# A change to a kernel

A Trainium2 kernel in raw Bass. Each change is traced through the code before it is run; then its result is given, and at the end why.

## The inputs

From the reference program:

~~~python
D_MODEL = 1024
BATCH = 1
SEQ = 256
DEPTH = 1
CHUNK = 64
D_SSM = D_MODEL // 2
SSM_GROUP = 16
N_GROUPS = D_SSM // SSM_GROUP
STATE = 64
N_HEADS = 8
HEAD_DIM = 64
D_ATTN = N_HEADS * HEAD_DIM
D_IN = D_SSM + 3 * D_ATTN
D_FF = 4 * D_MODEL
Q_BLOCK = 128
EPS = 1e-6
DT_MIN = 1e-3
DT_MAX = 1e-1
DEPTH_2 = 2
MLA_HEADS = 8
MLA_NOPE = 64
MLA_ROPE = 32
MLA_V = 64
MLA_Q_RANK = 256
MLA_KV_RANK = 128
NSA_HEADS = 8
NSA_KV_HEADS = 2
NSA_HPG = NSA_HEADS // NSA_KV_HEADS
NSA_HD = 64
NSA_ROT = NSA_HD // 4
L_CMP = 32
S_CMP = 16
CMP_HIDDEN = 128
L_SLC = 64
N_SEL = 16
WINDOW = 512
ROPE_THETA = 500000.0
D_FF_2 = 2816
ALPHA = (2 * DEPTH_2) ** 0.25
BETA = (8 * DEPTH_2) ** -0.25
LN_EPS = 1e-5
RMS_EPS = 1e-6
NEG = -1e30
BIG = 1e30
SPLITS = (MLA_Q_RANK, MLA_KV_RANK, MLA_ROPE, NSA_HEADS * NSA_HD, 6 * NSA_KV_HEADS * NSA_HD, 3 * NSA_HEADS, D_MODEL, D_MODEL)
D_IN_2 = sum(SPLITS)
_drawn_inputs = setup_inputs
def setup_inputs(seed=0):
    out = dict(first_inputs(seed))
    for name, value in second_inputs(seed + 1).items():
        if name != "x":
            out[name + "_2"] = value
    return out
def setup_inputs(seed=0):
    import zlib
    import numpy as np
    out = dict(_drawn_inputs(seed))
    spreads = {}
    factors = {'norm_mix': 5.144,
     'A_re': 64.0,
     'A_im': 3.159,
     'log_dt': 3.368,
     'B_re': 4.492,
     'B_im': 4.495,
     'C_re': 4.512,
     'C_im': 4.514,
     'b_glu': 8.0,
     'b_gate': 8.0,
     'norm_mlp': 3.25,
     'norm_final': 2.691,
     'q_norm_g_2': 8.0,
     'kv_norm_g_2': 8.0,
     'cmp_pe_k_2': 8.0,
     'cmp_k_w1_2': 3.432,
     'cmp_k_b1_2': 37.444,
     'cmp_k_w2_2': 3.366,
     'cmp_pe_v_2': 6.732,
     'cmp_v_b1_2': 8.0}
    for name, (base, spread) in spreads.items():
        noise = np.random.default_rng([zlib.crc32(name.encode()), seed]).standard_normal(out[name].shape)
        drawn = base * np.exp(spread * noise) if base else spread * noise
        out[name] = __import__('jax').numpy.asarray(drawn.astype(out[name].dtype))
    for name, factor in factors.items():
        out[name] = (out[name] * factor).astype(out[name].dtype)
    return out
~~~

## The kernel

This version passes the check below. Parts that the changes do not touch are left out, as marked.

~~~python
from contextlib import ExitStack
import numpy as np
import concourse.bass as bass
from concourse import mybir
F32 = mybir.dt.float32
F32R = mybir.dt.float32r
BF16 = mybir.dt.bfloat16
ALU = mybir.AluOpType
ACT = mybir.ActivationFunctionType
AX = mybir.AxisListType
P = 128
T = 256
NTT = T // P
D = 1024
KD = D // P
DS = 512
KS = DS // P
HEADS = 8
# ... lines 19 to 25 left out
SLAB = 2048
WCOLS = SLAB // KD
# ... lines 28 to 33 left out
Q_RANK, KV_RANK, ROPE_M = 256, 128, 32
# ... lines 35 to 63 left out
SLABS1 = FF1 // (2 * P)
SLABS2 = FF2 // (2 * P)
# ... lines 66 to 87 left out
def plan():
    slabs, used, last = [], [0, 0, 0], [1, 2]
    def oldest():
        return 3 - sum(last)
    def add(what, part, slot=None):
# ... lines 93 to 98 left out
    where = {}
    def mark(name):
        where[name] = len(slabs)
# ... lines 102 to 161 left out
def hybrid_ssm_attention_kernel(nc, a, out):
    slabs, where = plan()
    for n, (_, _, slot, _u) in enumerate(slabs):
# ... lines 165 to 168 left out
    for what, part, slot, _u in slabs:
        total[slot] += num_loads(what, part)
        loads_so_far.append(total[slot])
    with ExitStack() as ctx:
# ... lines 173 to 176 left out
        banks = ctx.enter_context(nc.psum_tensor("bank", [P, 8, 512], F32))
        bank = [banks[:, i, :] for i in range(8)]
        raw = sb("raw", [P, 3, SLAB])
        wh = sb("wh", [P, 3, SLAB], F32R)
        wl = sb("wl", [P, 3, SLAB], F32R)
# ... lines 182 to 185 left out
        uh, ul = u_parts[:, :, 0, :], u_parts[:, :, 1, :]
        bh = sb("bh", [P, KD, T], F32R)
        bl = sb("bl", [P, KD, T], F32R)
# ... lines 189 to 192 left out
        act_out = sb("act_out", [P, 2, T])
        hid = sb("hid", [P, 2, T])
# ... lines 195 to 208 left out
        earlier = sb("earlier", [P, P], BF16)
# ... lines 210 to 226 left out
        used = [sem(f"used{i}") for i in range(3)]
        dve_chain, act_chain, pool_chain = sem("dve_chain"), sem("act_chain"), sem("pool_chain")
        dve_n, act_n, pool_n = [0], [0], [0]
# ... lines 230 to 240 left out
        norm_out = sem("norm_out")
# ... lines 242 to 256 left out
        gate_half, gate_sum = sem("gate_half"), sem("gate_sum")
        up_half_out, up_sum = sem("up_half_out"), sem("up_sum")
        hid_ready = sem("hid_ready")
        tile_done, tile_half = sem("tile_done"), sem("tile_half")
        hid_step = sem("hid_step")
        hid_turned, relu_done = sem("hid_turned"), sem("relu_done")
        lin_free = [sem("lin_free0"), sem("lin_free1")]
        def two(b):
            return b[:, :].rearrange("p (a t) -> p a t", a=2)
        def chain(eng, count, s, ins):
            count[0] += 1
            ins.then_inc(s, 1)
            eng.wait_ge(s, count[0])
        def slab_view(buf, slot, kt, c):
            return buf[:, slot, 0:kt * c].rearrange("p (k c) -> p k c", c=c)
# ... lines 272 to 275 left out
        def slab_loads(what, part, slot):
# ... lines 277 to 299 left out
            if what == "in2":
# ... lines 301 to 303 left out
                if i == 1:
                    n1, n2 = KV_RANK + ROPE_M, 3 * HEADS
# ... lines 306 to 335 left out
        def sp_slab(sp, n, part=None, more=0):
            what, p0, slot, u = slabs[n]
            part = p0 if part is None else part
            if not (isinstance(more, int) and u + more == 0):
                sp.wait_ge(split[slot], more + u)
# ... lines 341 to 350 left out
        def act_round(act, n, more=0):
            what, part, slot, u = slabs[n]
            act.wait_ge(raw_full[slot], more * 16 + 16 * loads_so_far[n])
            if not (isinstance(more, int) and u + more == 0):
                act.wait_ge(used[slot], more + u)
            for src, dst in zip(slab_pieces(raw, n, False), slab_pieces(wh, n, True)):
                ins = act.copy(dst, src)
            ins.then_inc(rounded[slot], 1)
        def dve_split(dve, n, more=0):
            what, part, slot, u = slabs[n]
            dve.wait_ge(rounded[slot], more + u + 1)
            for src, upper, dst in zip(slab_pieces(raw, n, False), slab_pieces(wh, n, True), slab_pieces(wl, n, True)):
                ins = dve.tensor_tensor(dst, src, upper.bitcast(F32), ALU.subtract)
            ins.then_inc(split[slot], 1)
        def act_round_half(act, n, j):
            _w, _p, slot, u = slabs[n]
            if j == 0:
                act.wait_ge(raw_full[slot], 16 * loads_so_far[n])
                act.wait_ge(used[slot], u)
            c = slice(j * SLAB // 2, (j + 1) * SLAB // 2)
            ins = act.copy(wh[:, slot, c], raw[:, slot, c])
            if j == 1:
                ins.then_inc(rounded[slot], 1)
        def dve_split_quarter(dve, n, j):
            _w, _p, slot, u = slabs[n]
# ... lines 376 to 379 left out
            ins = dve.tensor_tensor(wl[:, slot, c], raw[:, slot, c], wh[:, slot, c].bitcast(F32), ALU.subtract)
            if j == 3:
                ins.then_inc(split[slot], 1)
        def pe_slab(pe, n, more=0):
            slot, u = slabs[n][2:]
            pe.wait_ge(split[slot], more + u + 1)
            return slot
        def mm3(pe, o, wa, wb, xa, xb, start, stop, swap=False):
            for n, (w, x) in enumerate(((wa, xa), (wa, xb), (wb, xa))):
                if swap:
                    w, x = x, w
                mm = pe.matmul(o, w, x, start=start and n == 0, stop=stop and n == 2, skip_group_check=True)
            return mm
# ... lines 393 to 398 left out
        def rows_part(pe, slot, b0, xh, xl, k0, tt, half):
            t = slice(tt * P, (tt + 1) * P)
            for k in range(2):
                mm = mm3(pe, two(bank[b0 + 2 * tt + half]), xh[:, k0 + k, t], xl[:, k0 + k, t],
                         feats(slab_view(wh, slot, 2, D)[:, k, :], half), feats(slab_view(wl, slot, 2, D)[:, k, :], half), False, False)
            return mm
        def rows_pe(pe, slot, b0, xh, xl, k0, j):
# ... lines 406 to 409 left out
            mm.then_inc(used[slot], 1)
        def rows_two(pe, b0, j, wait_a, wait_b):
# ... lines 412 to 419 left out
            mm.then_inc(used[slot_a], 1)
# ... lines 421 to 423 left out
            rows_part(pe, slot_b, b0, *b, 1, 1).then_inc(used[slot_b], 1)
        def ffn_pe(pe, n0, iters, has_up, ih0, j):
            per = 3 if has_up else 2
            net = net_index(j)
            def up_half(n, more, b, by_tile=False, turn=None):
                slot = pe_slab(pe, n, more)
                def upper(f, k):
                    return pe.matmul(two(bank[b + f]), slab_view(wh, slot, KD, WCOLS)[:, k, f * P:(f + 1) * P],
                                     u_parts[:, k, :, :], start=k == 0, stop=False, skip_group_check=True)
                def lower(f, k):
                    return pe.matmul(bank[b + f][:, 0:T], slab_view(wl, slot, KD, WCOLS)[:, k, f * P:(f + 1) * P], uh[:, k, :],
                                     start=False, stop=k == KD - 1, skip_group_check=True)
                for f in range(2):
                    for k in range(KD):
                        upper(f, k)
                    for k in range(KD):
                        mm = lower(f, k)
                    if by_tile and f == 0:
                        mm.then_inc(tile_done, 1)
                    if turn is not None and f == 0:
                        turn_product(turn)
                mm.then_inc(used[slot], 1)
            def turn_product(b):
                pe.wait_ge(hid_step, 2 * ih0 + 1)
                for f in range(2):
                    for tt in range(NTT):
# ... lines 450 to 459 stand in the diff
                rows_pe(pe, slot, 0, hh, hl, 0, j)
            def last_hidden(n, i, xh, xl):
                slot = pe_slab(pe, n)
                pe.wait_ge(hid_ready, i + ih0 + 1)
# ... lines 464 to 473 stand in the diff
                pe.wait_ge(res_copy_act, 4)
                gate(n1, b=6, turn=5)
            down(n1 + 1, 0)
            if has_up:
                up_half(n1 + 2, 0, 6)
            with pe.Fori(2, iters - 1, 1) as i:
                gate(n1, i - 1, i)
                down(n1 + 1, i - 1, i - 1)
# ... lines 482 to 488 stand in the diff
                     lambda: last_hidden(n1 + per, iters - 1, bh, bl))
        def ffn_split(eng, do, n0, iters, has_up, epilogue, opening, then=None):
# ... lines 491 to 498 stand in the diff
            def turn(i, more, at):
                step(at, "gate", i, more)
                step(at + 1, "down", i - 1, more)
                if has_up:
                    step(at + 2, "up", i, more)
            opening()
            with eng.Fori(2, iters - 2, 1) as i:
                turn(i, i - 1, n1)
            turn(iters - 2, 0, n1 + per * (iters - 3))
            last = n1 + per * (iters - 2)
            do(eng, last + 2)
            epilogue("gate", last, iters - 1, 0)
            if last + 3 < len(slabs):
                do(eng, last + 3)
            if then is not None:
                then("gate", iters - 1)
            if has_up:
                epilogue("up", last + 1, iters - 1, 0)
                if last + 4 < len(slabs):
                    do(eng, last + 4)
            epilogue("down", last + per - 1, iters - 2, 0)
            epilogue("down", last + per, iters - 1, 0)
        def net_index(j):
            return 0 if j == 2 else gated_net(j) + 1
        def gated_net(j):
            return 2 * ((j - 3) // 3) + (j - 3) % 3 // 2
        gate_z, up_z = gates[:, 0:2, :], gates[:, 2:4, :]
        def halves(b):
            return [banks[:, b:b + 2, h * T:(h + 1) * T] for h in range(2)]
        def seed(act, j, b0, scale, tt):
            if b0 == 4:
                act.wait_ge(bank_zero, (j - 1) // 3 + 1)
            else:
                act.wait_ge(norm_out, parts_count(j - 1, 1, 1))
            if j == 2:
                act.wait_ge(res_copy_act, 4)
            for half in range(2):
                ins = act.activation(two(bank[b0 + 2 * tt + half]), feats(res_tok[:, tt, :], half), ACT.Copy, scale=scale)
            ins.then_inc(seeded, 1)
        def ffn_act_engine(act, n0, iters, has_up, ih0, j, scale):
            net = net_index(j)
            def epilogue(what, n, i, more):
                if what == "down":
# ... lines 542 to 551 stand in the diff
                    act.copy(up_z, halves(6)[1]).then_inc(up_half_out, 1)
                    return
                if not (isinstance(i, int) and i == 0):
                    act.wait_ge(hid_ready, i + ih0)
                b = 6 if isinstance(i, int) and i == 1 and not has_up else 4
                act.copy(gate_z, halves(b)[1]).then_inc(gate_half, 1)
            def silu(what, i):
                if what == "gate" and has_up:
                    act.wait_ge(gate_sum, i + (ih0 - net))
                    act.activation(act_out[:, :, :], gate_z, ACT.Silu).then_inc(ffn_act, 1)
            def first_step(n, function, s):
                wait_used(act, n)
                act.activation(act_out[:, :, :], two(bank[4]), function).then_inc(s, 1)
            def round_product(b):
                act.wait_ge(hid_turned, net + 1)
                act.copy(hh[:, :, :], two(bank[b])).then_inc(hid_step, 1)
            def opening_gated():
# ... lines 569 to 574 left out
                epilogue("gate", n0 + 2, 1, 0)
                seed(act, j, 0, scale, 1)
                silu("gate", 1)
# ... lines 578 to 580 left out
            def opening_plain():
                act_round(act, n0 + 2)
                first_step(n0, ACT.Relu, relu_done)
                for tt in range(NTT):
                    seed(act, j, 0, scale, tt)
                round_product(5)
                epilogue("gate", n0 + 1, 1, 0)
                act_round(act, n0 + 3)
                act_round(act, n0 + 4)
            ffn_split(act, act_round, n0, iters, has_up, epilogue, opening_gated if has_up else opening_plain, then=silu)
# ... lines 591 to 596 stand in the diff
                    dve.tensor_tensor(gate_z, gate_z, halves(b)[0], ALU.add).then_inc(gate_sum, 1)
                    if has_up or not (isinstance(i, int) and i == iters - 1):
                        return
                if has_up and what == "down":
                    return
                if not has_up and what == "down":
                    i = i + 1
                    if isinstance(i, int) and i >= iters - 1:
                        return
# ... lines 606 to 612 stand in the diff
                    dve.tensor_tensor(bl[:, 0, :], hid[:, 0, :], bh[:, 0, :].bitcast(F32), ALU.subtract)
                    dve.wait_ge(up_half_out, i + (ih0 - SLABS1 + 1 - net))
                    dve.tensor_tensor(up_z[:, 1, :], up_z[:, 1, :], bank[7][:, 0:T], ALU.add).then_inc(up_sum, 1)
                    dve.wait_ge(up_sum, i + (ih0 - SLABS1 + 1 - net))
                    dve.tensor_tensor(hid[:, 1, :], act_out[:, 1, :], up_z[:, 1, :], ALU.mult).then_inc(hid_step, 1)
                    dve.wait_ge(hid_step, 2 * i + (2 * ih0 + 1))
                    dve.tensor_copy(bh[:, 1, :], hid[:, 1, :]).then_inc(hid_step, 1)
                    dve.wait_ge(hid_step, 2 * i + (2 * ih0 + 2))
                    dve.tensor_tensor(bl[:, 1, :], hid[:, 1, :], bh[:, 1, :].bitcast(F32), ALU.subtract).then_inc(hid_ready, 1)
                    return
                if has_up:
                    dve.wait_ge(up_half_out, i + (ih0 - SLABS1 + 1 - net))
                    dve.tensor_tensor(up_z, up_z, halves(6)[0], ALU.add).then_inc(up_sum, 1)
                    dve.wait_ge(up_sum, i + (ih0 - SLABS1 + 1 - net))
                    dve.wait_ge(ffn_act, i + (ih0 - SLABS1 + 1))
                    dve.tensor_tensor(hid[:, :, :], act_out[:, :, :], up_z, ALU.mult).then_inc(hid_step, 1)
                else:
                    if what == "down":
                        slot, u = slabs[n][2:]
                        dve.wait_ge(used[slot], more + u + 1)
                    dve.wait_ge(gate_sum, i + (ih0 - net))
                    dve.scalar_tensor_tensor(out=hid[:, :, :], in0=gate_z, scalar=0.0, in1=gate_z,
                                             op0=ALU.max, op1=ALU.mult).then_inc(hid_step, 1)
                dve.wait_ge(hid_step, 2 * i + (2 * ih0 + 1))
                last = isinstance(i, int) and i == iters - 1
                xh, xl = (bh[:, 0:2, :], bl[:, 0:2, :]) if last else (hh[:, :, :], hl[:, :, :])
                dve.tensor_copy(xh, hid[:, :, :]).then_inc(hid_step, 1)
                dve.wait_ge(hid_step, 2 * i + (2 * ih0 + 2))
                dve.tensor_tensor(xl, hid[:, :, :], xh.bitcast(F32), ALU.subtract).then_inc(hid_ready, 1)
            def lower_product(b):
                dve.wait_ge(hid_step, 2 * ih0 + 2)
                dve.tensor_tensor(hl[:, :, :], two(bank[b]), hh[:, :, :].bitcast(F32), ALU.subtract).then_inc(hid_ready, 1)
            def opening_gated():
                dve_split(dve, n0 + 3)
# ... lines 647 to 653 stand in the diff
                dve_split(dve, n0 + 5)
                epilogue("up", n0 + 4, 1, 0)
                dve_split(dve, n0 + 6)
            def opening_plain():
                dve.wait_ge(relu_done, 1)
                dve.tensor_tensor(hid[:, :, :], act_out[:, :, :], act_out[:, :, :], ALU.mult).then_inc(hid_step, 1)
                dve_split(dve, n0 + 2)
                lower_product(5)
                epilogue("gate", n0 + 1, 1, 0)
# ... lines 663 to 665 left out
            ffn_split(dve, dve_split, n0, iters, has_up, epilogue, opening_gated if has_up else opening_plain)
        BIG = ["mix1", "mlp1", "final1"] + [(w, l) for l in range(LAYERS) for w in ("fa", "mix", "fb")]
        BIG = {name: j for j, name in enumerate(BIG)}
# ... lines 669 to 684 left out
        LAST_SLAB = [None, where["out1"] + 3, where["ffn1"] + 2 * SLABS1 - 1]
        for l in range(LAYERS):
            LAST_SLAB += [where[("fa", l)] + 3 * SLABS2 - 1, where[("out2", l)] + 3, where[("fb", l)] + 3 * SLABS2 - 1]
        def out_count(j, tt, half):
            return 4 * (j - 1) + 2 * tt + half + 1
        def parts_count(j, tt, half):
            return KD + out_count(j, tt, half)
# ... lines 692 to 699 left out
        def big_act(act, j, next_round, eps):
            def round_half(tt):
                c = slice(tt * P, (tt + 1) * P)
                for half in range(2):
                    act.wait_ge(turned, 2 + out_count(j, tt, half))
                    act.copy(uh[:, 4 * half:4 * half + 4, c],
                             bank[2 * tt + half].rearrange("p (k t) -> p k t", k=4)).then_inc(norm_h, 1)
            act.activation(affine[:, 0, 1:2], quarter[:, 1:2], ACT.Sqrt)
            for tt in range(NTT):
# ... lines 709 to 713 left out
                if j == 1:
                    for half in range(2):
                        act.wait_ge(tok_out, out_count(j, tt, half))
                        act.copy(res_tok[:, tt, half * 512:(half + 1) * 512], z_sums(j, tt, half)).then_inc(res_copy_act, 1)
# ... lines 718 to 726 left out
        def big_stats(dve, j, rms, tt):
            link = lambda ins: chain(dve, dve_n, dve_chain, ins)
            link(half_stats(dve, j, tt, 1))
            ins = dve.bn_aggr(moments[:, tt, :], bn6[:, tt, :, :])
            if rms:
# ... lines 732 to 735 left out
        def big_out(dve, j, rms, tt):
            link = lambda ins: chain(dve, dve_n, dve_chain, ins)
            if not rms:
                dve.wait_ge(tok_stats, 2 * j + tt + 1)
            for half in range(2):
                c = slice(half * 512, (half + 1) * 512)
                if not rms:
                    link(dve.scalar_tensor_tensor(out=y_tok[:, tt, c], in0=z_sums(j, tt, half), scalar=moments[:, tt, 0:1],
                                                  in1=gain_t[:, c], op0=ALU.subtract, op1=ALU.mult))
# ... lines 745 to 747 left out
                if rms:
# ... lines 749 to 751 left out
                    ins = dve.scalar_tensor_tensor(out=res_tok[:, tt, c], in0=y_tok[:, tt, c], scalar=affine[:, tt, 0:1],
                                                   in1=bias_t[:, c], op0=ALU.mult, op1=ALU.add)
                ins.then_inc(tok_out, 1)
        def big_lower(dve, j, tt):
            c = slice(tt * P, (tt + 1) * P)
            for half in range(2):
                k = slice(4 * half, 4 * half + 4)
# ... lines 759 to 765 stand in the diff
                big_stats(dve, j, rms, tt)
                big_out(dve, j, rms, tt)
# ... lines 768 to 774 stand in the diff
                v = scaled_tile(k)
                chain(dve, dve_n, dve_chain, dve.tensor_copy(uh[:, k, :], v))
                dve.tensor_tensor(ul[:, k, :], v, uh[:, k, :].bitcast(F32), ALU.subtract).then_inc(norm_out, 1)
        def gain_loads(sp, j):
            g, b = {1: ("norm_mlp", None), 2: ("norm_final", None)}.get(j, ({3: "ln_f1", 4: "ln_mix", 5: "ln_f2"}[3 + j % 3],) * 2)
            if b is None:
                src = a[g] if j == 2 else a[g][0]
                sp.dma_start(gain_t, src.rearrange("(o d) -> o d", o=1).to_broadcast([P, D])).then_inc(gain_in, 16)
# ... lines 783 to 802 left out
        def norm_act(act, idx, tb, kt, scale, y, o_h, meanwhile=None):
            act.wait_ge(var_done, idx + 1)
            act.activation(rstd[:, :], bank[6][:, T:2 * T], ACT.Sqrt, scale=scale, bias=quarter[:, 1:2]).then_inc(root_done, 1)
            if meanwhile is not None:
                meanwhile()
            for k in range(kt):
                act.wait_ge(scaled, tb + k + 1)
                act.copy(o_h(k), y(k)).then_inc(small_h, 1)
        def norm_dve(dve, idx, tb, kt, gain, y, o_h, o_l):
            dve.wait_ge(root_done, idx + 1)
            chain(dve, dve_n, dve_chain, dve.reciprocal(rstd[:, :], rstd[:, :]))
            for k in range(kt + 2):
# ... lines 815 to 817 left out
                if k >= 2:
                    dve.wait_ge(small_h, tb + k - 1)
                    dve.tensor_tensor(o_l(k - 2), y(k - 2), o_h(k - 2).bitcast(F32), ALU.subtract).then_inc(small_out, 1)
# ... lines 821 to 824 left out
        tile_u = lambda k: uh[:, k, :]
        tile_l = lambda k: ul[:, k, :]
# ... lines 827 to 832 left out
        rows_in = flat(act_out)
# ... lines 834 to 837 left out
        c_nat = [flat(hid).rearrange("p (i a s) -> p i a s", i=4, a=2), flat(stat).rearrange("p (i a s) -> p i a s", i=4, a=2)]
# ... lines 839 to 864 left out
        def used_by(n):
            return slabs[n][2], slabs[n][3] + 1
        def wait_used(eng, n):
            slot, c = used_by(n)
            eng.wait_ge(used[slot], c)
        def lin_pe(pe, n, b, ready=None, kt=KD, c=WCOLS, tiles=2, xa=tile_u, xb=tile_l, inc=True):
            slot = pe_slab(pe, n)
            order = [(f, k) for f in range(tiles) for k in range(kt)]
            if ready is not None:
                order.sort(key=lambda x: x[1])
            for f, k in order:
                if ready is not None and f == 0:
                    ready(k)
                mm = mm3(pe, bank[b + f // 2][:, (f % 2) * T:(f % 2 + 1) * T],
                         slab_view(wh, slot, kt, c)[:, k, f * P:(f + 1) * P],
                         slab_view(wl, slot, kt, c)[:, k, f * P:(f + 1) * P],
                         xa(k), xb(k), k == 0 and (f % 2 == 0 or ready is None), k == kt - 1)
# ... lines 882 to 900 stand in the diff
                f, k = divmod(q, KD)
                mm = mm3(pe, bank[b][:, f * T:(f + 1) * T],
                         slab_view(wh, slot, KD, WCOLS)[:, k, f * P:(f + 1) * P],
                         slab_view(wl, slot, KD, WCOLS)[:, k, f * P:(f + 1) * P],
                         uh[:, k, :], ul[:, k, :], q == 0, k == KD - 1)
            if j == 3:
                mm.then_inc(used[slot], 1)
        def lin_tokens(pe, n, b, c0, width, c, kt=KD, at=0, xa=uh, xb=ul):
            slot = slabs[n][2]
            for tt in range(NTT):
                for k in range(kt):
                    mm = mm3(pe, bank[b][:, at + tt * width:at + (tt + 1) * width],
                             xa[:, k, tt * P:(tt + 1) * P], xb[:, k, tt * P:(tt + 1) * P],
                             slab_view(wh, slot, kt, c)[:, k, c0:c0 + width],
                             slab_view(wl, slot, kt, c)[:, k, c0:c0 + width], k == 0, k == kt - 1)
            return mm
        N_IN1, N_GATE1, N_GLU, N_UP1, N_OUT1, N_FFN1 = (where[w] for w in ("in1", "gate1", "glu", "up1", "out1", "ffn1"))
# ... lines 918 to 937 left out
        def b1_sp(sp):
            for tt in range(NTT):
                sp.dma_start(res_tok[:, tt, :], a["x"][0].rearrange("(a p) d -> p a d", p=P)[:, tt, :]).then_inc(x_in[tt], 16)
            for n in range(N_FFN1):
# ... lines 942 to 954 left out
            n0 = N_FFN1
# ... lines 956 to 959 left out
            with sp.Fori(1, SLABS1, 1) as i:
# ... lines 961 to 964 left out
            sp_slab(sp, n0 + 2 * SLABS1 - 1)
        def pool_consts(pool):
            def link(ins):
                chain(pool, pool_n, pool_chain, ins)
# ... lines 969 to 1003 left out
        def start_vectors(eng, names):
            for name in names:
# ... lines 1006 to 1011 left out
                eng.dma_start(rows_in[r0:r0 + src.shape[0], 0:P], src).then_inc(vec_in, 16)
# ... lines 1013 to 1054 left out
        def b1_dve_params(dve):
# ... lines 1056 to 1063 left out
            dve.tensor_tensor(col(FRAC), col(TURNS), col(WHOLE), ALU.subtract).then_inc(prep_dve, 1)
# ... lines 1065 to 1139 left out
        def dve_phase(dve, i):
# ... lines 1141 to 1143 left out
            dve.tensor_tensor(s, s, c, ALU.subtract).then_inc(ph_ready, 1)
# ... lines 1145 to 1176 left out
        def dve_state(dve, s):
# ... lines 1178 to 1187 left out
            dve.tensor_tensor(hid[:, :, :], two(bank[s % 2]), sin2, ALU.mult).then_inc(bu_free, 1)
# ... lines 1189 to 1198 left out
            dve.tensor_tensor(p[:, 2:4, :], act_out[:, :, :], sin2, ALU.mult).then_inc(prod_done, 1)
# ... lines 1200 to 1255 left out
        def act_o(act, j):
            act.wait_ge(av_done, 2 * j + 2)
            act.copy(bh[:, KS + j, :], bank[6][:, 0:T]).then_inc(o_half, 1)
        def dve_o(dve, j):
            dve.wait_ge(o_half, j + 1)
            dve.tensor_tensor(bl[:, KS + j, :], bank[6][:, 0:T], bh[:, KS + j, :].bitcast(F32), ALU.subtract).then_inc(o_taken, 1)
        def pe_slab1(pe, g, half=None):
# ... lines 1263 to 1268 left out
            if g == 0:
                lin_pe(pe, n, b, lambda k: pe.wait_ge(norm_out, k + 1))
# ... lines 1271 to 1279 left out
            if half != 0:
                mm.then_inc(used[slot], 1)
# ... lines 1282 to 1401 left out
        def act_up(act, n0, r, q):
            p = q // 2
            if q % 2:
                for f in range(2):
                    k = 4 * p + 2 * f
                    act.wait_ge(merged_sum, 4 * r + 2 * p + f + 1)
                    act.copy(uh[:, k:k + 2, :], merged[:, k:k + 2, :]).then_inc(merged_h, 1)
# ... lines 1409 to 1415 left out
        def dve_merge(dve, r, p, read):
# ... lines 1417 to 1420 left out
            for f, k in enumerate(two_tiles):
                dve.wait_ge(merged_h, 4 * r + 2 * p + f + 1)
                dve.tensor_tensor(ul[:, k, :], merged[:, k, :], uh[:, k, :].bitcast(F32), ALU.subtract).then_inc(merged_l, 1)
# ... lines 1424 to 1428 left out
        def act_evict(act, g):
            wait_used(act, N_IN1 + g)
            b = bank[4 + g % 2]
            if g < 2:
                act.copy(us[:, 2 * g:2 * g + 2, :], two(b)).then_inc(lin_free[g % 2], 1)
            elif g < 8:
                o = (qT[:, 2 * (g - 2):2 * (g - 2) + 2, :] if g < 4 else kT[:, 2 * (g - 4):2 * (g - 4) + 2, :] if g < 6
                     else v_tok[:, :, (g - 6) * WCOLS:(g - 5) * WCOLS])
                act.activation(o, two(b), ACT.Copy, scale=SCALE_N if g < 4 else 1.0).then_inc(lin_free[g % 2], 1)
# ... lines 1438 to 1442 left out
        def b1_act(act):
# ... lines 1444 to 1457 left out
            for half in range(2):
                c = slice(half * SLAB // 2, (half + 1) * SLAB // 2)
                act.copy(wh[:, 0, c], raw[:, 0, c]).then_inc((first_half, rounded[0])[half], 1)
            act.wait_ge(prep_dve, 2)
            for k in range(KD):
                act.wait_ge(turned, k // 4 + 1)
                if k >= 4:
                    act.wait_ge(norm_out, k - 3)
# ... lines 1466 to 1538 left out
            for i in range(2):
                link(act.activation(us[:, 2 * i:2 * i + 2, :], us[:, 2 * i:2 * i + 2, :], ACT.Gelu_apprx_tanh))
                act.copy(bh[:, 2 * i:2 * i + 2, :], us[:, 2 * i:2 * i + 2, :]).then_inc(gelu_h, 1)
# ... lines 1542 to 1549 left out
            for i in range(2):
                act.wait_ge(glu_y, i + 1)
                act.copy(bh[:, 2 * i:2 * i + 2, :], us[:, 2 * i:2 * i + 2, :]).then_inc(glu_h, 1)
# ... lines 1553 to 1562 left out
            ffn_act_engine(act, N_FFN1, SLABS1, False, 0, 2, 0.5)
            big_act(act, 2, N_FFN1 + 2 * SLABS1 + 1, 1)
        def b1_dve(dve):
            link = lambda ins: chain(dve, dve_n, dve_chain, ins)
# ... lines 1567 to 1569 left out
            dve.tensor_tensor(wl[:, 0, c], raw[:, 0, c], wh[:, 0, c].bitcast(F32), ALU.subtract).then_inc(split[0], 1)
# ... lines 1571 to 1621 left out
            for i in range(2):
                dve.wait_ge(gelu_h, i + 1)
                dve.tensor_tensor(bl[:, 2 * i:2 * i + 2, :], us[:, 2 * i:2 * i + 2, :], bh[:, 2 * i:2 * i + 2, :].bitcast(F32),
                                  ALU.subtract).then_inc(gelu_l, 1)
# ... lines 1626 to 1634 left out
            for i in range(2):
                dve.wait_ge(glu_h, i + 1)
                dve.tensor_tensor(bl[:, 2 * i:2 * i + 2, :], us[:, 2 * i:2 * i + 2, :], bh[:, 2 * i:2 * i + 2, :].bitcast(F32),
                                  ALU.subtract).then_inc(glu_l, 1)
# ... lines 1639 to 1641 left out
            dve_gate(dve, N_UP1 + 3, 2, "A", 0, gated)
            dve_merge(dve, 0, 0, 3)
            dve_split(dve, N_OUT1 + 1)
            dve_gate(dve, N_UP1 + 4, 0, "A", 1, gated)
            dve_merge(dve, 0, 1, 4)
            for q in range(4):
                if q < 3:
# ... lines 1649 to 1655 stand in the diff
        kc, vc, ks, kw = (shared[:, 1024 + i * T:1024 + (i + 1) * T] for i in range(4))
        ksw = shared[:, 1024 + 2 * T:1024 + 4 * T].rearrange("p (a t) -> p a t", a=2)
        vsw = shared[:, 2048:2560].rearrange("p (w a d) -> p a w d", w=2, a=NTT)
        vs, vw = (shared[:, 2048 + i * T:2048 + (i + 1) * T].rearrange("p (a d) -> p a d", a=NTT) for i in range(2))
        vm = shared[:, 2560:3584].rearrange("p (a d) -> p a d", a=NTT)
        qm, km = sq, tmp
        cq = small[:, 0:512].rearrange("p (k t) -> p k t", k=2)
# ... lines 1663 to 1675 left out
        probs = [flat(hid)[:, 0:ATT], flat(act_out)[:, 0:ATT], late[:, 0:ATT], late[:, ATT:2 * ATT]]
        probs_t = [flat(stat)[:, 0:ATT], small[:, 768:768 + ATT], late[:, 2 * ATT:3 * ATT], late[:, 3 * ATT:4 * ATT]]
        p_cmp_t = small[0:N_CMP, 1344:3392]
        x_f = [flat(act_out)[:, 0:480], flat(hid)[:, 0:480]]
        x_halves = [[flat(t_)[:, 512 * i:512 * i + 480] for t_ in (bh, bl)] for i in range(2)]
# ... lines 1681 to 1703 left out
        def b2_ffn_sp(sp, l, tag):
# ... lines 1705 to 1707 left out
            with sp.Fori(1, SLABS2 - 1, 1) as i:
# ... lines 1709 to 1714 left out
            for n in range(3 * SLABS2 - 4, 3 * SLABS2):
                sp_slab(sp, n0 + n)
        def b2_sp(sp, l):
# ... lines 1718 to 1721 left out
            for n in range(where[("in2", l)], where[("fb", l)]):
                if n == where[("out2", l)]:
# ... lines 1724 to 1726 left out
            b2_ffn_sp(sp, l, "fb")
# ... lines 1728 to 1758 left out
        def pe_values(pe, l, p):
            pair = [unit(p, e) for e in range(2)]
            w = pair[0][4]
            first = w is None or w == 1
# ... lines 1763 to 1777 left out
                for e in range(2):
                    h = pair[e][3]
                    pe.matmul(o[e][:, 0:T], vcc[:, e * HD:(e + 1) * HD], p_cmp_t[:, h * T:(h + 1) * T], start=False, stop=True,
                              skip_group_check=True).then_inc(o_done, 1)
        def out_group(p):
            return p if p < HEADS // 2 else HEADS // 2 + (p - HEADS // 2) // 2
        def b2_pe(pe, l):
# ... lines 1785 to 1791 stand in the diff
                if i == 1:
                    pe.wait_ge(v_read, l + 1)
                elif i == 2:
                    pe.wait_ge(norm_in, norms[("q", l)][1] + 2)
                elif i >= 3:
                    pe.wait_ge(lin2[i % 2], 8 * l + (i - 1) // 2)
                slot = slabs[n][2]
                if i != 1:
                    lin_pe(pe, n, b)
                else:
                    pe_slab(pe, n)
                    c = KV_RANK + ROPE_M + 3 * HEADS
                    for k in range(KD):
                        mm3(pe, bank[b][:, 0:T], slab_view(wh, slot, KD, c)[:, k, 0:P], slab_view(wl, slot, KD, c)[:, k, 0:P],
                            uh[:, k, :], ul[:, k, :], k == 0, k == KD - 1)
                    for k in range(KD):
                        mm = mm3(pe, bank[b][0:56, T:2 * T], slab_view(wh, slot, KD, c)[:, k, P:c],
                                 slab_view(wl, slot, KD, c)[:, k, P:c], uh[:, k, :], ul[:, k, :], k == 0, k == KD - 1)
                    mm.then_inc(used[slot], 1)
# ... lines 1811 to 1825 left out
            slot = pe_slab(pe, n)
            for k in range(2):
                pe.wait_ge(small_out, qt + k + 1)
            for h in range(HEADS):
                for k in range(2):
                    mm = mm3(pe, bank[h // 2][0:QK_M, (h % 2) * T:(h % 2 + 1) * T],
                             slab_view(wh, slot, 2, HEADS * QK_M)[:, k, h * QK_M:(h + 1) * QK_M],
                             slab_view(wl, slot, 2, HEADS * QK_M)[:, k, h * QK_M:(h + 1) * QK_M],
                             hh[:, k, :], hl[:, k, :], k == 0, k == 1)
            mm.then_inc(used[slot], 1)
            pe_perm(pe, l, 3)
            pe.wait_ge(small_out, vt + 1)
            def cmp_hidden(i):
                n = where[("cmp", l)] + i
                slot = pe_slab(pe, n)
                pe.wait_ge(x_l, 2 * l + i + 1)
                xh, xl = (t_.rearrange("p (s c) -> p s c", s=16) for t_ in x_halves[i])
                for k in range(16):
                    mm = mm3(pe, bank[6 + i][0:2 * N_CMP, 0:P], slab_view(wh, slot, 16, P)[:, k, :], slab_view(wl, slot, 16, P)[:, k, :],
                             xh[:, k, :], xl[:, k, :], k == 0, k == 15, swap=True)
                mm.then_inc(used[slot], 1)
# ... lines 1847 to 1858 left out
            slot = pe_slab(pe, n)
            wk = lambda w_: slab_view(w_, slot, 1, 2 * HEADS * HD)[:, 0, :].rearrange("p (h c) -> p h c", h=HEADS)
            for tt in range(NTT):
                pe.wait_ge(lin2[tt], 8 * l + 3)
                c = slice(tt * P, (tt + 1) * P)
                mm = mm3(pe, bank[4 + tt][:, :], ckh[:, c], ckl[:, c], wk(wh)[:, :, HD:], wk(wl)[:, :, HD:], True, True)
            mm.then_inc(tok_done, 1)
            cmp_turn(1)
            for h in range(HEADS):
                if h % 2 == 0:
                    pe.wait_ge(m_sined, 4 * l + h // 2 + 1)
                mm = mm3(pe, bank[h // 2][0:HD, (h % 2) * T:(h % 2 + 1) * T], wk(wh)[:, h, 0:HD], wk(wl)[:, h, 0:HD], ckh[:, :], ckl[:, :],
                         True, True)
            mm.then_inc(used[slot], 1)
# ... lines 1873 to 1944 left out
        def act_turned(act, l, p, e):
# ... lines 1946 to 1949 left out
            act.copy(probs_t[2 * (p % 2) + e], bank[2 + e][:, 0:ATT]).then_inc(t_taken, 1)
# ... lines 1951 to 1963 left out
        def act_gates(act, l, i):
            wait_used(act, where[("gate2", l)] + i)
            act.activation(gates[:, 2 * i:2 * i + 2, :], two(bank[4 + i % 2]), ACT.Tanh, scale=0.5).then_inc(lin2[i % 2], 1)
        def b2_act(act, l):
            link = lambda ins: chain(act, act_n, act_chain, ins)
            nj = BIG[("fa", l)]
# ... lines 1970 to 1974 left out
            act.copy(vsw, bank[5].rearrange("p (a w d) -> p a w d", a=NTT, w=2)).then_inc(v_read, 1)
            for i in range(6):
# ... lines 1977 to 1985 left out
                if i == 0:
                    act.copy(cq, two(b)).then_inc(norm_in, 2)
                    idx, tb = norms[("q", l)]
                    norm_squares(act, tb, 2, lambda k: cq[:, k, :])
                elif i == 1:
                    act.copy(ckv, b[:, 0:T]).then_inc(norm_in, 1)
                    act.activation(gn_f, b[32:56, T:2 * T], ACT.Tanh, scale=0.5).then_inc(gn_in, 1)
                    act.copy(kpe, b[0:ROPE_M, T:2 * T]).then_inc(lin2[1], 1)
# ... lines 1994 to 1996 left out
                elif i in (2, 3):
                    act.activation(rope_raw[r % 2], two(b), ACT.Copy, scale=SCALE_N).then_inc(lin2[i % 2], 1)
# ... lines 1999 to 2001 left out
                elif i == 4:
                    act.copy(rope_raw[r % 2][:, 0, :], b[:, 0:T])
                    act.copy(vc, b[:, T:2 * T]).then_inc(lin2[0], 2)
                else:
                    act.copy(rope_raw[r % 2], two(b)).then_inc(lin2[1], 1)
# ... lines 2007 to 2011 left out
            act.wait_ge(tok_out, out_count(nj, 1, 1))
            for b in range(4):
                act.activation(qm[0:QK_M, 2 * b:2 * b + 2, :], two(bank[b])[0:QK_M], ACT.Copy, scale=SCALE_M).then_inc(m_read, 1)
            for i in range(2):
# ... lines 2016 to 2018 left out
                act.copy(ctok[i], bank[6 + i][0:2 * N_CMP, 0:P]).then_inc(ctok_in, 1)
            act_round(act, where[("ukv", l)] + 2)
            act.wait_ge(tok_done, l + 1)
            for tt in range(NTT):
                act.copy(vm[:, tt, :], bank[4 + tt][:, :]).then_inc(lin2[tt], 1)
# ... lines 2024 to 2028 left out
            for b in range(4):
                act.copy(km[0:HD, 2 * b:2 * b + 2, :], two(bank[b])[0:HD]).then_inc(km_k, 1)
# ... lines 2031 to 2035 left out
            for s in range(NP + 2):
# ... lines 2037 to 2046 left out
                if s >= 2 and group_ends(s - 2):
                    act.wait_ge(o_done, NU * l + 2 * (s - 1))
                    act.copy(bh[:, out_group(s - 2), :], bank[6][:, 0:T]).then_inc(o2_half, 1)
# ... lines 2050 to 2067 left out
        def dve_rope(dve, l, r):
# ... lines 2069 to 2074 left out
            dve.tensor_tensor(rope_tmp[:, 0:w, :], two(bank[7])[:, 0:w, :], bc(sin_n), ALU.mult).then_inc(bank7_free, 1)
# ... lines 2076 to 2097 left out
        def b2_dve(dve, l):
            link = lambda ins: chain(dve, dve_n, dve_chain, ins)
            TT = lambda o, x, y, op: link(dve.tensor_tensor(o, x, y, op))
            nj = BIG[("fa", l)]
            ffn_dve_engine(dve, where[("fa", l)], SLABS2, True, SLABS1 + 2 * l * SLABS2, nj)
            n0 = where[("in2", l)]
            big_dve(dve, nj, False, n0 + 1)
            dve_split(dve, n0 + 2)
            for i in range(7):
# ... lines 2107 to 2121 left out
                if i >= 5:
# ... lines 2123 to 2128 left out
                    dve.tensor_tensor(x_halves[c][1], x_f[c], x_halves[c][0].bitcast(F32), ALU.subtract).then_inc(x_l, 1)
# ... lines 2130 to 2133 left out
            for b in range(4):
                dve.wait_ge(m_perm, 4 * l + b + 1)
                dve.tensor_tensor(m_sin[r, 2 * b:2 * b + 2, :], two(bank[b])[r], bc(sin_m, r), ALU.mult).then_inc(m_sined, 1)
# ... lines 2137 to 2166 left out
            dve.tensor_tensor(s3, s3, bc3(c_sums[:, 0, :]), ALU.subtract).then_inc(cs_shift, 1)
# ... lines 2168 to 2174 left out
            for s in range(NP + 2):
# ... lines 2176 to 2187 left out
                if s >= 2 and group_ends(s - 2):
                    dve.wait_ge(o2_half, 8 * l + out_group(s - 2) + 1)
                    dve.tensor_tensor(bl[:, out_group(s - 2), :], bank[6][:, 0:T], bh[:, out_group(s - 2), :].bitcast(F32),
                                      ALU.subtract).then_inc(o2_taken, 1)
            for b in range(2):
                dve.wait_ge(lin2[b], 8 * (l + 1))
            for q in range(4):
                dve_split(dve, where[("proj", l)] + q + 2)
                dve_up(dve, where[("proj", l)], l + 1, q)
# ... lines 2197 to 2206 stand in the diff
            dve.wait_ge(gain_in, gains_loaded(J_LAST))
            for tt in range(NTT):
                half_stats(dve, J_LAST, tt, 0)
                big_stats(dve, J_LAST, False, tt)
                dve.wait_ge(tok_stats, 2 * J_LAST + tt + 1)
                for half in range(2):
                    dve.scalar_tensor_tensor(out=feats(y_tok[:, tt, :], half), in0=two(z_sums(J_LAST, tt, half)),
                                             scalar=moments[:, tt, 0:1], in1=feats(gain_t, half), op0=ALU.subtract, op1=ALU.mult)
# ... lines 2215 to 2275 left out
~~~

## The check

Each version is built for the chip and then run in the instruction-level simulator with its race detector on. The run must end, and the outputs must be finite and agree with the reference within bounds. A version can fail by a data race, a semaphore race, a deadlock, NaN or inf, wrong values, a read of memory that it has not written, or a refusal by the build. The simulator fills memory that was never written with NaN and refuses most reads of bytes that still belong to an earlier tile.

## Change 1, to the kernel above

~~~diff
--- before.py
+++ after.py
@@ -450,10 +450,10 @@
                         mm = pe.matmul(bank[b][:, f * T + tt * P:f * T + (tt + 1) * P], hid[:, tt, f * P:(f + 1) * P],
                                        ident[:, :], is_transpose=True, start=f + tt == 0, stop=True, skip_group_check=True)
                 mm.then_inc(hid_turned, 1)
-            def gate(n, more=0, i=None, b=4, turn=None):
+            def gate(n, more=0, i=None, b=4, turn=None, by_tile=False):
                 if i is not None:
                     pe.wait_ge(gate_sum, i + (ih0 - net - 1))
-                up_half(n, more, b, turn=turn)
+                up_half(n, more, b, by_tile, turn)
             def down(n, i, more=0):
                 slot = pe_slab(pe, n, more)
                 pe.wait_ge(hid_ready, i + ih0 + 1)
@@ -464,10 +464,9 @@
                 return slot, xh, xl, 0
             if not has_up:
                 pe.wait_ge(res_copy_act, 2)
-            first_tokens(pe, n0, 4, j - 1)
+            first_tokens(pe, (n0, n0 + 1) if has_up else (n0,), (4, 5), j - 1)
             n1 = n0 + (2 if has_up else 1)
             if has_up:
-                first_tokens(pe, n0 + 1, 6)
                 pe.wait_ge(ffn_act, ih0 - SLABS1 + 1)
                 gate(n1, turn=7)
             else:
@@ -482,7 +481,7 @@
                 if has_up:
                     up_half(n1 + 2, i - 1, 6)
             n1 += per * (iters - 2)
-            gate(n1, 0, iters - 1)
+            gate(n1, 0, iters - 1, by_tile=not has_up)
             if has_up:
                 up_half(n1 + 1, 0, 6, by_tile=True)
             rows_two(pe, 0, j, lambda: last_hidden(n1 + per - 1, iters - 2, hh, hl),
@@ -491,8 +490,10 @@
             per = 3 if has_up else 2
             n1 = n0 + per - 1
             def step(n, what, i, more=0):
+                if has_up:
+                    do(eng, n + 2, more)
                 epilogue(what, n, i, more)
-                if n + 2 < len(slabs):
+                if not has_up:
                     do(eng, n + 2, more)
                 if then is not None:
                     then(what, i)
@@ -542,10 +543,17 @@
                     return
                 slot, u = slabs[n][2:]
                 if what == "up" and isinstance(i, int) and i == iters - 1:
-                    act.wait_ge(tile_done, gated_net(j) + 1)
+                    act.wait_ge(tile_done, net + 1)
                     act.copy(up_z[:, 0, :], bank[6][:, T:2 * T]).then_inc(tile_half, 1)
                     act.wait_ge(used[slot], more + u + 1)
                     act.copy(up_z[:, 1, :], bank[7][:, T:2 * T]).then_inc(up_half_out, 1)
+                    return
+                if not has_up and isinstance(i, int) and i == iters - 1:
+                    act.wait_ge(hid_ready, i + ih0)
+                    act.wait_ge(tile_done, net + 1)
+                    act.copy(gate_z[:, 0, :], bank[4][:, T:2 * T]).then_inc(tile_half, 1)
+                    act.wait_ge(used[slot], more + u + 1)
+                    act.copy(gate_z[:, 1, :], bank[5][:, T:2 * T]).then_inc(gate_half, 1)
                     return
                 act.wait_ge(used[slot], more + u + 1)
                 if what == "up":
@@ -591,6 +599,35 @@
         def ffn_dve_engine(dve, n0, iters, has_up, ih0, j):
             net = net_index(j)
             def epilogue(what, n, i, more):
+                if what == "gate" and not has_up and isinstance(i, int) and i == iters - 1:
+                    link = lambda ins: chain(dve, dve_n, dve_chain, ins)
+                    for f in range(2):
+                        if f == 0:
+                            dve.wait_ge(tile_half, net + 1)
+                        else:
+                            dve.wait_ge(gate_half, i + (ih0 - net))
+                        ins = dve.tensor_tensor(gate_z[:, f, :], gate_z[:, f, :], bank[4 + f][:, 0:T], ALU.add)
+                        if f == 1:
+                            ins.then_inc(gate_sum, 1)
+                            dve.wait_ge(gate_sum, i + (ih0 - net))
+                        else:
+                            link(ins)
+                        ins = dve.scalar_tensor_tensor(out=hid[:, f, :], in0=gate_z[:, f, :], scalar=0.0, in1=gate_z[:, f, :],
+                                                       op0=ALU.max, op1=ALU.mult)
+                        if f == 1:
+                            ins.then_inc(hid_step, 1)
+                            dve.wait_ge(hid_step, 2 * i + (2 * ih0 + 1))
+                        else:
+                            link(ins)
+                        ins = dve.tensor_copy(bh[:, f, :], hid[:, f, :])
+                        if f == 1:
+                            ins.then_inc(hid_step, 1)
+                            dve.wait_ge(hid_step, 2 * i + (2 * ih0 + 2))
+                        else:
+                            link(ins)
+                        ins = dve.tensor_tensor(bl[:, f, :], hid[:, f, :], bh[:, f, :].bitcast(F32), ALU.subtract)
+                    ins.then_inc(hid_ready, 1)
+                    return
                 if what == "gate":
                     dve.wait_ge(gate_half, i + (ih0 - net))
                     b = 6 if isinstance(i, int) and i == 1 and not has_up else 4
@@ -606,7 +643,7 @@
                 if has_up and isinstance(i, int) and i == iters - 1:
                     link = lambda ins: chain(dve, dve_n, dve_chain, ins)
                     dve.wait_ge(ffn_act, i + (ih0 - SLABS1 + 1))
-                    dve.wait_ge(tile_half, gated_net(j) + 1)
+                    dve.wait_ge(tile_half, net + 1)
                     link(dve.tensor_tensor(up_z[:, 0, :], up_z[:, 0, :], bank[6][:, 0:T], ALU.add))
                     link(dve.tensor_tensor(hid[:, 0, :], act_out[:, 0, :], up_z[:, 0, :], ALU.mult))
                     link(dve.tensor_copy(bh[:, 0, :], hid[:, 0, :]))
@@ -647,7 +684,7 @@
                 dve_split(dve, n0 + 2)
                 wait_used(dve, n0 + 1)
                 dve.wait_ge(ffn_act, ih0 - SLABS1 + 1)
-                dve.tensor_tensor(hid[:, :, :], act_out[:, :, :], two(bank[6]), ALU.mult).then_inc(hid_step, 1)
+                dve.tensor_tensor(hid[:, :, :], act_out[:, :, :], two(bank[5]), ALU.mult).then_inc(hid_step, 1)
                 lower_product(7)
                 dve_split(dve, n0 + 4)
                 epilogue("gate", n0 + 2, 1, 0)
@@ -759,7 +796,7 @@
                 dve.wait_ge(norm_h, out_count(j, tt, half))
                 dve.tensor_tensor(ul[:, k, c], bank[2 * tt + half].rearrange("p (k t) -> p k t", k=4),
                                   uh[:, k, c].bitcast(F32), ALU.subtract).then_inc(norm_out, 1)
-        def big_dve(dve, j, rms, next_split):
+        def big_dve(dve, j, rms, next_split, split_first=False):
             dve.wait_ge(gain_in, gains_loaded(j))
             half_stats(dve, j, 0, 0)
             for tt in range(NTT):
@@ -768,7 +805,8 @@
                 if tt == 0:
                     half_stats(dve, j, 1, 0)
                 big_lower(dve, j, tt)
-            dve_split(dve, next_split)
+                if tt == (0 if split_first else 1):
+                    dve_split(dve, next_split)
         def start_parts(dve):
             for k in range(KD):
                 dve.wait_ge(norm_v, k + 1)
@@ -882,19 +920,21 @@
             if inc:
                 mm.then_inc(used[slot], 1)
             return mm
-        def first_tokens(pe, n, b, j=None):
-            slot = pe_slab(pe, n)
-            w, v = slab_view(wh, slot, KD, WCOLS), slab_view(wl, slot, KD, WCOLS)
+        def first_tokens(pe, ns, bs, j):
             for tt in range(NTT):
                 c = slice(tt * P, (tt + 1) * P)
-                if tt == 1 and j is not None:
+                if tt == 1:
                     turn_half(pe, j, 1)
-                for k in range(KD):
-                    if k % 4 == 0 and j is not None:
-                        pe.wait_ge(norm_out, parts_count(j, tt, k // 4))
-                    mm = mm3(pe, bank[b][:, tt * WCOLS:(tt + 1) * WCOLS], uh[:, k, c], ul[:, k, c], w[:, k, :], v[:, k, :],
-                             k == 0, k == KD - 1)
-            mm.then_inc(used[slot], 1)
+                for n, b in zip(ns, bs):
+                    slot = pe_slab(pe, n)
+                    w, v = slab_view(wh, slot, KD, WCOLS), slab_view(wl, slot, KD, WCOLS)
+                    for k in range(KD):
+                        if k % 4 == 0:
+                            pe.wait_ge(norm_out, parts_count(j, tt, k // 4))
+                        mm = mm3(pe, bank[b][:, tt * WCOLS:(tt + 1) * WCOLS], uh[:, k, c], ul[:, k, c], w[:, k, :], v[:, k, :],
+                                 k == 0, k == KD - 1)
+                    if tt == 1:
+                        mm.then_inc(used[slot], 1)
         def lin_quarter(pe, n, b, j):
             slot = slabs[n][2]
             for q in range(4 * j, 4 * j + 4):
@@ -1649,7 +1689,7 @@
                     dve_split(dve, N_OUT1 + q + 2)
             big_dve(dve, 1, True, N_OUT1 + 5)
             ffn_dve_engine(dve, N_FFN1, SLABS1, False, 0, 2)
-            big_dve(dve, 2, True, N_FFN1 + 2 * SLABS1 + 1)
+            big_dve(dve, 2, True, N_FFN1 + 2 * SLABS1 + 1, True)
         cos_n, sin_n, cos_m, sin_m = (tables[:, i * T:(i + 1) * T] for i in range(4))
         perm_n, perm_m = tables[:, 4 * T:4 * T + P], tables[:, 4 * T + P:4 * T + 2 * P]
         q_n = shared[:, 0:1024].rearrange("p (h t) -> p h t", h=HPG)
@@ -1785,7 +1825,7 @@
             nj = BIG[("fa", l)]
             ffn_pe(pe, where[("fa", l)], SLABS2, True, SLABS1 + 2 * l * SLABS2, nj)
             n0 = where[("in2", l)]
-            first_tokens(pe, n0, 5, nj)
+            first_tokens(pe, (n0,), (5,), nj)
             for i in range(6):
                 n = n0 + 1 + i
                 b = 4 + i % 2
@@ -2197,10 +2237,10 @@
             for q in range(4):
                 if q < 3:
                     dve_split(dve, where[("out2", l)] + q + 2)
-            big_dve(dve, nj + 1, False, where[("out2", l)] + 5)
+            big_dve(dve, nj + 1, False, where[("out2", l)] + 5, True)
             ffn_dve_engine(dve, where[("fb", l)], SLABS2, True, SLABS1 + (2 * l + 1) * SLABS2, nj + 2)
             if l < LAYERS - 1:
-                big_dve(dve, nj + 2, False, where[("fb", l)] + 3 * SLABS2 + 1)
+                big_dve(dve, nj + 2, False, where[("fb", l)] + 3 * SLABS2 + 1, True)
         J_LAST = 8
         def dve_output(dve):
             link = lambda ins: chain(dve, dve_n, dve_chain, ins)
~~~

### Trace

1. Hunks in order.
 - `gate` takes `by_tile` and passes it to `up_half`, which raises `tile_done`.
 - `ffn_pe` makes one `first_tokens` call: slabs n0, n0+1 into banks 4, 5 when gated (was 4, 6), n0 into bank 4 when plain.
 - The last plain gate gets `by_tile=not has_up`.
 - `step`: gated nets run `do` before `epilogue`.
 - ACT epilogue: the tile target becomes net+1, and the last plain gate is copied in two halves from banks 4, 5.
 - DVE epilogue: a new branch for that gate, on `gate_z`, `hid`, `bh`, `bl`; `tile_half` target net+1.
 - DVE `opening_gated` reads bank 5.
 - `big_dve` gets `split_first`.
 - `first_tokens` loops token halves outside and slabs inside.
 - Callers: True for j=2, nj+1, nj+2; the in2 call becomes one-element tuples.

2. Semaphore targets of `tile_done`. The plain net (net 0) now adds the first increment, by `mm.then_inc(tile_done, 1)` after f=0. Each gated net adds one from `up_half(n1 + 1, 0, 6, by_tile=True)`. Since `net_index` is `gated_net(j) + 1`, the first gated net has net=1 and waits for 2; the next waits for 3. `tile_half` has one increment per net from ACT and the same targets. Counts agree.

3. Last plain gate, PE and ACT. PE enters after `pe.wait_ge(gate_sum, i + (ih0 - net - 1))`, so banks 4 and 5 have been read for the previous iteration. f=0 writes bank 4 only, then `tile_done` reaches 1. ACT waits `hid_ready, i + ih0`, so DVE has consumed the old `gate_z`, then reads bank 4 while PE writes bank 5. These are distinct banks, and the Trainium skill's PSUM page confines collisions to one bank and quadrant. Bank 5 is read only after `used[slot]`.

4. Same gate, DVE. It waits `tile_half` 1 before touching `gate_z[:, 0, :]` and bank 4, so ACT is finished there. While DVE reads bank 4, ACT may read bank 5. For f=1 it waits `gate_half, i + 0`; ACT gives one increment per gate, so increment i is the second-half copy. Sum, max-multiply and round at f=0 are each followed by a `link` wait. At f=1 they carry `gate_sum`, `hid_step`, `hid_step`, with waits i, 2i+1, 2i+2. That keeps one `gate_sum` and two `hid_step` per hidden tile. The f=0 lower subtraction has no increment, but `hid_ready` sits on a later DVE instruction of the strict FIFO queue, after waited ones.

5. Is the square then done twice for iters-1? The final calls pass "down" with iters-2 and iters-1; DVE turns these into i=iters-1 and i=iters and returns at `if isinstance(i, int) and i >= iters - 1`. The turn before handles "down" iters-3, i.e. hidden iters-2. One square per tile. The added chain calls are outside the `Fori`, so `dve_n` stays exact.

6. Could `do` before `epilogue` stall gated nets? In a middle trip, step "gate" i splits the slab whose slot was used by up i-1; PE's up i-1 needs earlier hidden tiles only. Step "down" i-1 needs PE's gate i, which waits `gate_sum` i-1, finished a turn earlier. Step "up" i needs PE's down i-1, which waits hidden i-1, finished in the last turn's "up" epilogue. ACT uses the same order, so `rounded` arrives before its own epilogue waits. First trip: n0+5 prepares n0+7, after the opening prepared up to n0+6. The last step prepares last+1, and the unchanged code goes on with last+2. No cycle.

7. Bank 5 in the gated opening. `gate(n1, turn=7)` writes bank 4 for f=0, after `ffn_act` shows ACT has read it. It would write bank 5 for f=1, while DVE may still read the first up product there. Between them stands `turn_product(turn)`, whose first line is `pe.wait_ge(hid_step, 2 * ih0 + 1)`. DVE raises that step on the very multiply that reads `two(bank[5])`. The overwrite is ordered. DVE starts that read after `wait_used(dve, n0 + 1)`, given only on tt=1.

8. Bank 5 at the first write, tt=0. After the out projection `seed` uses b0=4, bank 4+2*tt+half, so tt=0 sums lie in 4 and 5, tt=1 sums in 6 and 7. `norm_out` at parts_count(j-1, 0, 0) comes from `big_lower(0)`, after `big_out(0)` read both halves on DVE. Banks 6 and 7 stay untouched until tt=1. After an FFN the sums lie in 0..3. Closed by that wait.

9. PE now waits for the split of n0+1 before `turn_half(pe, j, 1)`. Under the old DVE order that would be a cycle: the split followed `big_lower(1)`, which needs the tt=1 transposes. `split_first` puts it after `big_lower(0)`. All three sites that precede gated nets pass True: 2, nj+1, nj+2. Indices: out2+5 is n0+1, since out has four slabs; 2*SLABS1+1 and 3*SLABS2+1 likewise. Plain and in2 callers have one slab and keep False.

10. That split waits for ACT's `rounded` of n0+1. ACT does it inside `big_act(act, j, next_round, eps)`; if that round stood after the tt=1 waits, DVE's `big_stats(1)` would never be reached. The position of the round is in left-out lines, so this stays open. Its slot is free in any case: its earlier user is the first of the two slabs of `rows_two`, finished before the transposes.

11. Operands: all additions are DVE operations with at most one PSUM input, and ACT copies into fp32 SBUF. The `used` increments stay one per slab.

12. Weighing: the riskiest printed access is the f=1 gate write into bank 5, closed by the `hid_step` wait in `turn_product`. The remaining risk is ACT's unprinted round position, which would hang the run. No printed line shows a fault, so the forecast is a pass with that reservation.

Verdict before the run: it passes the check (chance of passing: 69 in 100).

### Result

The version failed with a data race.

~~~text
PsumBankConflict: PSUM bank conflict (core 0): PE WRITE(bank) and the earlier Activation READ(bank) both use PSUM bank 6, partitions 0-31, and nothing orders them: the earlier instruction is Activation instruction #310 and engine PE is only synchronized with Activation instructions through #309.
Prior Instruction I-1144 : ACT TensorCopy wait:S[used0]>=34 out=[dt.float32@gates_set+512:[[4096, 128], [1, 512]]] in=[dt.float32@bank_set+3328:[[4096, 128], [512, 2], [1, 256]]]  update:S[up_half_out]++1
Current Instruction I-6673 :  PE Matmult wait:S[split0]>=35 out=[dt.float32@bank_set+3072:[[4096, 128], [1, 512]]] in=[dt.float32r@u_parts_set:[[4096, 128], [1, 512]], dt.float32r@wh_set:[[6144, 128], [1, 128]]] start_tensor_calc=True stop_tensor_calc=False tile_size=(128, 128) tile_position=(0, 0) 
~~~

## Trying a fix

PE's write comes from `upper` in `up_half`, with start set, on bank 6 after `split0` 35. Activation's #310 is the two-tile `up_half_out` copy of `halves(6)[1]`, after `used0` 34. In the middle trips `down` waits `hid_ready` before the next up product. The tail has no such wait: `gate(n1, 0, iters - 1)` waits only `gate_sum` of iters-2, and the last up product follows at once. Its slab is two after up iters-2. Formerly `step` prepared it after that epilogue, so its split covered the reads on both engines; with `do` first, #309 is likely its rounding. The DVE read of `halves(6)[0]` lost its order too. PE needs the `up_sum` of iters-2, which follows both reads. Restoring the order in `step` would undo the change.

~~~diff
--- before.py
+++ after.py
@@ -484,4 +484,5 @@
             gate(n1, 0, iters - 1, by_tile=not has_up)
             if has_up:
+                pe.wait_ge(up_sum, iters - 2 + (ih0 - SLABS1 + 1 - net))
                 up_half(n1 + 1, 0, 6, by_tile=True)
             rows_two(pe, 0, j, lambda: last_hidden(n1 + per - 1, iters - 2, hh, hl),
~~~

DVE raises `up_sum` after waiting for the Activation copy and reading banks 6 and 7 itself, so one wait orders both readers. Each gated net adds iters-1 increments; the target is 9 in the first and 19 in the second, matching DVE's own wait. That epilogue needs PE work only up to up iters-2, so no cycle appears. The remaining risk is a later fault hidden by this one, such as the unprinted round position in `big_act`. Chance of passing: 86 in 100.

The patched version passed the check.

The run confirms the `up_sum` wait as the cure in the simulator; the patched version was not run on a chip. The wait takes back only PE's early start of the last up product; the other trips and `do`'s new order stay. No other printed place needs it. The cause's "Restoring the order in `step` would undo the change" is false: it would take back one hunk of several. Which instruction #309 is remains unproven.

## Why change 1 failed

The deciding rule is in the message: an access needs ordering after another engine's earlier access to the same PSUM bank and partitions. Before the change the split of slab last+1 gave it, because that split followed DVE's epilogue. By the Trainium skill's PSUM page a TensorE write colliding with a ScalarE or VectorE read raises an error and spoils data. DVE's add directly follows the split that releases PE, so harm on a chip is possible (not run).

The trace in hindsight. Step 6 went wrong. It examined `do(eng, n + 2, more)` ahead of `epilogue` for cycles only, and never asked what the old order had protected. Its "Step "up" i needs PE's down i-1" names an earlier user of the split's slot, which bounds when the split may run and not when PE may write bank 6. For the last turn it also names the wrong user: the message gives `used0` 34 for up iters-2 and `split0` 35 for the last up product, so slab last+1 takes the slot of up iters-2 itself. The same step noted that the last step prepares last+1, which is the slab of the unguarded write. Listing the waits before `up_half(n1 + 1, 0, 6, by_tile=True)` gives `gate_sum` and `split[slot]`, and neither now follows the bank 6 reads.

Step 12's "No printed line shows a fault" is therefore false, and its riskiest access, the bank 5 write, was properly closed in step 7. The hang left open in step 10 did not appear: the patched version changes none of that order and ran to its end in the simulator.

To carry over. When an instruction that raises a semaphore is moved ahead of other accesses, as a slab's split is here ahead of an epilogue, check which of those accesses its semaphore had ordered for the waiting engine. Do so separately for the peeled last turn, where the loop's `hid_ready` wait no longer precedes the write.
